# A change to a kernel

A Trainium2 kernel in raw Bass. Each change is traced through the code before it is run; then its result is given, and at the end why.

## The inputs

From the reference program:

~~~python
D_MODEL = 1024
BATCH = 1
SEQ = 512
DEPTH = 2
GRID_W = 64
MIX_WIDTH = 2 * D_MODEL
FOURIER_WIDTH = MIX_WIDTH // 2
N_FOURIER_GROUPS = 4
FOURIER_GROUP = FOURIER_WIDTH // N_FOURIER_GROUPS
ATTN_WIDTH = MIX_WIDTH - FOURIER_WIDTH
HEAD_DIM = 128
N_Q_HEADS = ATTN_WIDTH // HEAD_DIM
N_KV_HEADS = 2
Q_PER_KV = N_Q_HEADS // N_KV_HEADS
KV_WIDTH = N_KV_HEADS * HEAD_DIM
Q_BLOCK = 128
ROPE_THETA = 10000.0
ROPE_AXIS_DIM = HEAD_DIM // 2
RNN_WIDTH = MIX_WIDTH
N_RNN_BLOCKS = 16
RNN_BLOCK = RNN_WIDTH // N_RNN_BLOCKS
CONV_WIDTH = 4
CONV_LEFT = 2
RG_LRU_C = 8.0
NORM_EPS = 1e-6
EVEN_IN_WIDTH = 2 * FOURIER_WIDTH + ATTN_WIDTH + 2 * KV_WIDTH + ATTN_WIDTH
EVEN_SPLITS = (FOURIER_WIDTH,
               2 * FOURIER_WIDTH,
               2 * FOURIER_WIDTH + ATTN_WIDTH,
               2 * FOURIER_WIDTH + ATTN_WIDTH + KV_WIDTH,
               2 * FOURIER_WIDTH + ATTN_WIDTH + 2 * KV_WIDTH)
DEPTH_2 = 1
CHUNK = 64
EPS = 1e-6
GDN_HEADS = 8
GDN_DK = 128
def setup_inputs(seed=0):
    out = dict(first_inputs(seed))
    for name, value in second_inputs(seed + 1).items():
        if name != "x":
            out[name + "_2"] = value
    return out
def setup_inputs(seed=0):
    import zlib
    import numpy as np
    out = dict(_drawn_inputs(seed))
    spreads = {}
    factors = {'q_gain': 8.0,
     'k_gain': 4.675,
     'gate_a_b': 8.0,
     'gate_x_b': 5.785,
     'gdn_out_norm_w_2': 3.96,
     'hgrn_out_norm_w_2': 2.722,
     'norm_xattn_w_2': 5.196,
     'norm_mem_w_2': 5.15,
     'router_group_b_2': 64.0,
     'router_expert_b_2': 30.743,
     'final_norm_w_2': 7.628,
     'norm_ffn_w_2': 8.0}
    for name, (base, spread) in spreads.items():
        noise = np.random.default_rng([zlib.crc32(name.encode()), seed]).standard_normal(out[name].shape)
        drawn = base * np.exp(spread * noise) if base else spread * noise
        out[name] = jnp.asarray(drawn.astype(out[name].dtype))
    for name, factor in factors.items():
        out[name] = (out[name] * factor).astype(out[name].dtype)
    return out
~~~

## The kernel

This version passes the check below. Parts that the changes do not touch are left out, as marked.

~~~python
from contextlib import ExitStack
import numpy as np
import concourse.bass as bass
from concourse import mybir
F32 = mybir.dt.float32
F32R = mybir.dt.float32r
I32 = mybir.dt.int32
U32 = mybir.dt.uint32
ACT = mybir.ActivationFunctionType
ALU = mybir.AluOpType
AX = mybir.AxisListType
P = 128
SEQ = 512
NT = SEQ // P
D = 1024
KD = D // P
# ... lines 17 to 19 left out
GROUPS, GROUP = 4, 256
# ... lines 21 to 29 left out
NE = NG * EPG
FF = 512
BLK = 64
NRB = SEQ // BLK
OVER = 2 * SEQ // BLK - 1
BLOCKS = NE + OVER
RAW = 4
SPL = 2
UNIT = 4 * 512
def constants():
# ... lines 40 to 42 left out
    half = GROUP // 2
    out["c_dft_c"] = (np.concatenate([np.cos(ang)[:, :half + 1], np.sin(ang)[:, 1:half]], 1) / np.sqrt(GROUP)).astype(np.float32)
    s = np.arange(SEQ)
    half = SEQ // 2
    quarter = half // 2
    def turn(k, s):
        return 2.0 * np.pi * ((s[:, None] * k[None, :]) % SEQ) / SEQ
    even, odd = np.arange(0, half + 1, 2), np.arange(1, half, 2)
    low, up = np.arange(quarter), np.arange(1, quarter + 1)
# ... lines 52 to 62 left out
    same = lambda w: i // w == j // w
# ... lines 64 to 82 left out
def build(nc, io):
    ctx = ExitStack()
    sems = {}
    REUSED = {
# ... lines 87 to 118 left out
        "l2_var": ("qk_var", 1),
        "s_o": ("z_act", 18),
        "mg_hi": ("fw_hi", KD),
        "l2_sq": ("ix", 2 * RB),
        "l2_std": ("qk_std", 1),
        "g_act": ("lam_exp", 1),
        "g_ecum": ("lb_sig", 1),
        "s_ws": ("z_done", GROUPS),
        "s_ope": ("y_done", KD),
        "s_ds": ("fw_done", KD),
        "l2_ss": ("par_T", 4),
        "g_cum": ("gate_done", 4 * RB),
        "router_in": ("h_saved", 16),
        "last_in": ("h_back", 16),
        "late_in": ("dft_in", 96),
# ... lines 134 to 144 stand in the diff
        "hnT_pe": ("g_kvT", 2 * HEADS),
        "rt_taken": ("g_ready", 1),
        "rt_exp": ("l2_inv", 2),
        "rt_act": ("ab_act", 2),
        "summed": ("g_kv", 2 * HEADS),
        "g_intra": ("rg_a", 2 * RB),
        "g_decT": ("conv2_base", 3 * HEADS),
        "g_DT": ("conv_base", RB),
        "cum_out": ("rg_sqrt", 2 * RB // BATCH),
        "cum_saved": ("x_in1", 16),
        "cum_back": ("x_in2", 16),
        "l2_saved": ("x_in3", 16),
        "l2_back": ("x_in0", 16),
    }
    def after(name, n):
        return sem(name), (REUSED[name][1] + n if name in REUSED else n)
    def sem(name):
        if name in REUSED:
            name = REUSED[name][0]
        if name not in sems:
            sems[name] = ctx.enter_context(nc.semaphore(name))
        return sems[name]
    BASE = 16512
    cursor = [BASE]
    def place(name, shape, dtype=F32):
        n = int(np.prod(shape[1:])) * 4
        t = nc.alloc_sbuf_tensor_at(name, shape, dtype, offset=cursor[0])
# ... lines 172 to 181 left out
    def view(name, region, shape, dtype=F32, at=0):
        return nc.alloc_sbuf_tensor_at(name, shape, dtype, offset=regions + region * REG + at)
# ... lines 184 to 187 left out
    rope_at = cursor[0]
# ... lines 189 to 192 left out
    mark_a = place("mark_a", [P, 2])
# ... lines 194 to 196 left out
    psum = [ctx.enter_context(nc.psum_tensor(f"bank{b}", [P, 512], F32)) for b in range(8)]
    def dram(name, shape):
        return nc.dram_tensor(name, shape, F32, kind="Internal").ap()
    h_dram = dram("h_dram", [SEQ, D])
    hT_dram = nc.dram_tensor("hT_dram", [P, KD, SEQ], F32R, kind="Internal").ap()
    hn_dram = dram("hn_dram", [2 * SEQ + 1, D])
    r_dram = dram("r_dram", [SEQ, D])
    y_dram = dram("y_dram", [2 * SEQ + 1, D])
# ... lines 205 to 214 left out
    evac_total = {"A": 0, "D": 0}
    used_total = [0]
    def panel(srcs, evac, nj=4):
        us = [unit(s) for s in srcs]
        for u in us[:-1]:
            used_total[0] += 1
            u["free"] = ("unit_used", used_total[0])
        p = dict(units=[u["split"] for u in us], evac=evac, nj=nj, done=done_total[0], at=evac_total[evac])
        done_total[0] += nj
        evac_total[evac] += nj
        us[-1]["free"] = ("panel_done", done_total[0])
# ... lines 226 to 229 left out
    def two_panels(firsts, lasts, evac):
        us = [[unit(s) for s in srcs] for srcs in firsts]
        ends = [unit(s) for s in lasts]
        for u in us[0] + us[1]:
# ... lines 234 to 236 left out
        for head, end in zip(us, ends):
# ... lines 238 to 243 left out
    def wcol(w, c0, k0=0, rows=D):
# ... lines 245 to 249 left out
    C2 = [AB + 2 * HEADS + D * k for k in range(7)]
    pn = {}
    pn["f_in"] = [panel(wcol(even_in, c), "A") for c in (0, 512)]
    pn["f_gate"] = [panel(wcol(even_in, D + c), "A") for c in (0, 512)]
    pn["qkv"] = [panel(wcol(even_in, 2 * D + c), "A") for c in (0, 512, 1024)]
    pn["a_gate"] = [panel(wcol(even_in, 2 * D + 1536 + c), "A") for c in (0, 512)]
    pn["even_out"] = [panel(wcol(even_out, c, rows=2 * D), "D") for c in (0, 512)]
    pn["xr"], pn["r_gate"] = [], []
    for c in range(0, RNN, 512):
        pn["xr"] += [tall(odd_in, c, "D"), tall(odd_in, c + 256, "D")]
        pn["r_gate"] += [tall(odd_in, RNN + c, "A"), tall(odd_in, RNN + c + 256, "A")]
    oo = [wcol(odd_out, c, rows=RNN) for c in (0, 512)]
    pn["odd_out"] = two_panels([oo[0][:3], oo[1][:3]], [oo[0][3], oo[1][3]], "D")
    TALL = pn["xr"][0]
    OUT0 = panels[pn["odd_out"][0]]["units"][0]
    pn["qkv2"] = [tall(w2, c, "D") for c in range(0, AB, 256)]
    pn["og_a"] = [panel(wcol(w2, C2[0] + c), "A") for c in (0, 512)]
    pn["gate_a"] = [panel(wcol(w2, C2[5] + c), "A") for c in (0, 512)]
    pn["br_a"] = [panel(wcol(io["w_branch_a_2"][0], c), "D") for c in (0, 512)]
# ... lines 269 to 273 left out
    pn["br_b"] = [panel(wcol(io["w_branch_b_2"][0], c), "D") for c in (0, 512)]
    pn["mix_out"] = [panel(wcol(io["w_out_2"][0], c), "D") for c in (0, 512)]
    pn["xk"] = [panel(wcol(io["xattn_wkv_2"][0], c), "A") for c in (0, 512)]
    pn["xv"] = [panel(wcol(io["xattn_wkv_2"][0], D + c), "A", nj=MEM // P) for c in (0, 512)]
    pn["xq"] = [panel(wcol(io["xattn_wq_2"][0], c), "A") for c in (0, 512)]
    pn["xo"] = [panel(wcol(io["xattn_wo_2"][0], c), "D") for c in (0, 512)]
    resid = view("resid", 0, [P, NT, D])
    hT_hi, hT_lo = view("hT_hi", 1, [P, KD, SEQ], F32R), view("hT_lo", 2, [P, KD, SEQ], F32R)
    xs = view("xs", 3, [P, NT, D])
    prow = view("prow", 7, [P, 3, P], at=12288)
    normed = {"even": xs, "odd": view("xs_odd", 4, [P, NT, D]), "final": view("xs_final", 7, [P, NT, D]), "x": xs, "ffn": xs, "last": xs}
# ... lines 285 to 306 left out
    probs += [nc.alloc_sbuf_tensor_at(f"probs{2 + b}", [P, SEQ], F32, offset=rope_at + 2048 * b) for b in range(2)]
# ... lines 308 to 316 left out
    final_gain = view("final_gain", 3, [P, D])
# ... lines 318 to 334 left out
    og = view("og", 3, [P, NT, D])
# ... lines 336 to 342 left out
    hv = view("hv", 4, [P, NT, D])
# ... lines 344 to 348 left out
    mem_tok, mem_xs = view("mem_tok", 5, [P, MEM // P, D]), view("mem_xs", 5, [P, MEM // P, D], at=8192)
    memT_hi, memT_lo = view("memT_hi", 6, [P, KD, MEM], F32R), view("memT_lo", 6, [P, KD, MEM], F32R, at=8192)
    xqT, xkT = view("xqT", 3, [P, KD, SEQ]), view("xkT", 4, [P, KD, MEM])
    xv = view("xv", 4, [P, MEM // P, D], at=8192)
# ... lines 353 to 355 left out
    scan_mask = nc.alloc_sbuf_tensor_at("scan_mask", [P, SEQ], F32, offset=rope_at)
    out_norm = nc.alloc_sbuf_tensor_at("out_norm", [P, 2, HD], F32, offset=rope_at + 2048)
    gdn_par = nc.alloc_sbuf_tensor_at("gdn_par", [P, 2, HEADS], F32, offset=rope_at + 3072)
    hnT = view("hnT", 4, [P, KD, SEQ])
    ffn_gain = view("ffn_gain", 7, [P, D])
# ... lines 361 to 374 left out
    before = scratch("before", [P, NT + 1, NE])
# ... lines 376 to 386 left out
    tok_of = scratch("tok_of", [BLK, BLOCKS + 1], I32)
    over = scratch("over", [P, OVER + 1], I32)
    hot_r = view("hot_r", 5, [P, 2 * NT, BLK], at=6144)
    hot_b = view("hot_b", 5, [P, 2 * NT, BLOCKS + 1], at=4096)
    eraw = [raw[(len(units) + k) % RAW] for k in range(4)] + [view(f"eraw{k}", 2, [P, 4, 512], at=8192 * k) for k in range(2)]
    e_hi, e_lo = [], []
    for k in range(6):
        if k < 2:
            m = (len(split_of) + k) % SPL
            e_hi.append(w_hi[m])
            e_lo.append(w_lo[m])
        else:
            r = (1, 3, 4, 7)[k - 2]
            e_hi.append(view(f"e_hi{k}", r, [P, 4, 512], F32R))
            e_lo.append(view(f"e_lo{k}", r, [P, 4, 512], F32R, at=8192))
    xg = view("xg", 5, [BLK, D])
    bT = view("bT", 5, [P, KD, 2, BLK], F32R, at=4096)
    g_rows, u_rows = (view(n, 5, [P, FF // P, P], at=at) for n, at in (("g_rows", 8192), ("u_rows", 10240)))
    fold = view("fold", 5, [P, BLK], at=12288)
# ... lines 406 to 413 stand in the diff
    T0, T1, T2, T3 = 200, 232, 264, 296
    ABC, GG, BETA, NBETA, CUM, ECUM, EREST, SB, ELAST, PICK, DEC8 = 328, 392, 424, 456, 488, 520, 552, 584, 616, 648, 712
    qk_gain = small[:, ABC:ABC + 2 * HD].rearrange("p (k d) -> p k d", d=HD)
    def col(c, n=1):
        return small[:, c:c + n]
    def pcol(c, n=1):
        return par[:, c:c + n]
    def f32(ap):
        return ap.bitcast(F32)
    class Chain:
        def __init__(self, eng, name):
            self.eng, self.sem, self.n = eng, sem(name), 0
        def __call__(self, ins):
            self.n += 1
            ins.then_inc(self.sem, 1)
# ... lines 429 to 441 left out
    for k in range(RAW):
        slot = (len(units) + k) % RAW
        REUSED[f"e_in{k}"] = (f"raw_in{slot}", 16 * len(range(slot, len(units), RAW)))
# ... lines 445 to 471 left out
    def _(sp):
        x_rows = io["x"][0].rearrange("(t p) d -> p t d", p=P)
        def x_tiles(ts):
            for t in ts:
                sp.dma_start(resid[:, t], x_rows[:, t]).then_inc(sem(f"x_in{t}"), 16)
        sp.dma_start(ident, io["c_masks"][0]).then_inc(sem("first_in"), 16)
        sp.dma_start(prow[G_EVEN:G_EVEN + KD, 0], io["even_norm"][0].rearrange("(r p) -> r p", p=P)).then_inc(sem("first_in"), 16)
        x_tiles((0, 1))
        for u in units:
# ... lines 481 to 483 left out
            if n >= RAW:
                sp.wait_ge(sem("lo_done"), units[n - RAW]["split"] + 1)
# ... lines 486 to 488 left out
            sp.dma_start(dst, u["src"]).then_inc(sem(f"raw_in{s}"), 16)
# ... lines 490 to 495 left out
        def fetch(b, e, ks, first=False):
            for k in ks:
                if not first:
                    if k < 4:
                        sp.wait_ge(sem("gu_lo"), 4 * b + (k - 3))
                    else:
                        sp.wait_ge(sem("d_lo"), 2 * b + (k - 5))
                sp.dma_start(eraw[k][:], expert(e, k)).then_inc(sem(f"e_in{k}"), 16)
        GU, DN = range(4), (4, 5)
        for k in GU:
            u = units[len(units) - RAW + k]
            sp.wait_ge(sem("lo_done"), u["split"] + 1)
            fetch(0, 0, [k], True)
        together(sp, 20)
        fetch(0, 0, DN, True)
        fetch(1, 1, GU)
        with sp.Fori(1, NE - 1) as e:
            fetch(e + 1, e + 1, GU)
            fetch(e, e, DN)
        fetch(NE - 1, NE - 1, DN)
        together(sp, 23)
        n_over = sp.value_load(over[0:1, OVER:OVER + 1], min_val=0, max_val=OVER)
        with sp.If(n_over > 0):
            with sp.Fori(NE, BLOCKS) as b:
                e = sp.value_load(over[0:1, bass.ds(b - NE, 1)], min_val=0, max_val=NE - 1)
                fetch(b, e, GU)
                fetch(b, e, DN)
            sp.wait_ge(sem("y_saved"), 16 * BLOCKS)
# ... lines 524 to 530 stand in the diff
            sp.wait_ge(sem("norm_rows"), at_row("last", t))
            sp.dma_start(out[:, t], resid[:, t]).then_inc(sem("out_saved"), 16)
        sp.wait_ge(*after("out_saved", 16 * NT))
    def raw_arrived(eng, n):
        eng.wait_ge(sem(f"raw_in{n % RAW}"), 16 * (n // RAW + 1))
    @block.gpsimd
    def _(pool):
        def load(dst, src, name):
            pool.dma_start(dst, src).then_inc(sem(name), 16)
        def rows(r, k, src):
            n = src.shape[0]
            load(prow[r:r + n, k], src, "par_in")
        def vec(a):
            return a.rearrange("(r p) -> r p", p=P)
        rows(G_ODD, 0, vec(io["odd_norm"][0]))
        rows(G_MIX, 0, vec(io["norm_mix_w_2"][0]))
# ... lines 547 to 557 left out
        load(masks[:, 1:], io["c_masks"][1:].rearrange("k p n -> p k n"), "dft_in")
        load(tokid[:], io["c_tok"], "dft_in")
        load(dft_c[:], io["c_dft_c"].rearrange("(k p) n -> p k n", p=P), "dft_in")
        load(dft_s[:], io["c_dft_s"], "dft_in")
        load(dft_q[:], io["c_dft_q"], "dft_in")
        load(four_w[:], io["fourier_w"][0].rearrange("g (k p) e -> p (g k) e", p=P), "dft_in")
        load(rope[:], io["c_rope"].rearrange("r (t p) n -> p r t n", p=P), "rope_in")
        together(pool, 1)
        load(qk_gain[:, 0], io["q_gain"].to_broadcast([P, HD]), "gain_in")
        load(qk_gain[:, 1], io["k_gain"].to_broadcast([P, HD]), "gain_in")
        together(pool, 7)
        load(scan_mask[:], io["c_scan"], "late_in")
        load(out_norm[:, 0], io["gdn_out_norm_w_2"].to_broadcast([P, HD]), "late_in")
        load(out_norm[:, 1], io["hgrn_out_norm_w_2"].to_broadcast([P, HD]), "late_in")
        load(gdn_par[:, 0], io["gdn_a_log_2"].to_broadcast([P, HEADS]), "late_in")
        load(gdn_par[:, 1], io["gdn_dt_bias_2"].to_broadcast([P, HEADS]), "late_in")
        pool.wait_ge(sem("norm_rows"), at_row("odd", NT - 1))
        load(r_dram.rearrange("(t p) d -> p t d", p=P), resid[:], "resid_out")
        def gate_weights(blk):
            for g, w in enumerate(("gate_a_w", "gate_x_w")):
                load(gate_w[blk % 2][:, g], io[w][0][:, blk].rearrange("d c e -> c d e"), f"gates_in{blk % 2}")
# ... lines 579 to 588 left out
        load(resid[:], r_dram.rearrange("(t p) d -> p t d", p=P), "resid_back")
        load(final_gain[:], io["final_norm"].rearrange("(a d) -> a d", a=1).to_broadcast([P, D]), "final_in")
        pool.wait_ge(sem("norm_rows"), at_row("final", NT - 1))
        load(h_dram.rearrange("(t p) d -> p t d", p=P), resid[:], "h_saved")
        pool.wait_ge(sem("norm_lo"), feat_at["mix"] + KD)
        load(hT_dram, hT_lo[:], "hT_saved")
        pool.wait_ge(*after("h_saved", 16))
        load(w_ab[:], w2[:, AB:AB + 2 * HEADS].rearrange("(k p) n -> p k n", p=P), "w_ab_in")
# ... lines 597 to 604 left out
        for n in range(0, 2 * HEADS, 4):
# ... lines 606 to 608 left out
            for e in range(4):
                h, half = (n + e) // 2, e % 2
                q = qkvT[:, h, 256 * half:256 * half + 256].rearrange("p (c j) -> p c j", j=P)
# ... lines 612 to 621 left out
                part(e, nm16[e][:, 0], 3).then_inc(sem("g_M128"), 1)
        together(pool, 13)
        load(hT_lo[:], hT_dram, "hT_back")
        pool.wait_ge(sem("y_T"), 2 * KD)
        load(resid[:], h_dram.rearrange("(t p) d -> p t d", p=P), "h_back")
        last = panels[pn["br_b"][-1]]
        pool.wait_ge(sem("panel_done"), last["done"] + last["nj"])
        load(mem_tok[:], io["mem_2"][0].rearrange("(t p) d -> p t d", p=P), "mem_in")
        together(pool, 21)
        load(ffn_gain[:], io["norm_ffn_w_2"].to_broadcast([P, D]), "router_in")
        load(w_router[:, :, 0:NG], io["router_group_w_2"][0].rearrange("(k p) n -> p k n", p=P), "router_in")
        load(w_router[:, :, NG:], io["router_expert_w_2"][0].rearrange("(k p) n -> p k n", p=P), "router_in")
        load(b_router[:, 0:NG], io["router_group_b_2"].to_broadcast([P, NG]), "router_in")
        load(b_router[:, NG:], io["router_expert_b_2"].to_broadcast([P, NE]), "router_in")
        pool.wait_ge(sem("norm_rows"), at_row("ffn", NT - 1))
        hn_at = hn_dram[0:2 * SEQ].rearrange("(a t p) d -> p a t d", p=P, t=NT)
# ... lines 638 to 643 stand in the diff
                pool.wait_ge(sem("x_T"), b)
            pool.indirect_dma_start(out=xg[:], out_offset=None, in_=hn_dram,
                                    in_offset=bass.IndirectOffsetOnAxis(ap=tok_of[:, b:b + 1], axis=0),
# ... lines 647 to 654 stand in the diff
        pool.wait_ge(sem("xg_clear"), 1)
        for b in range(NE):
            gather(b)
            if b >= 3:
                scatter(b - 3)
        for b in range(NE - 3, NE):
            scatter(b)
        n_over = pool.value_load(over[0:1, OVER:OVER + 1], min_val=0, max_val=OVER)
        with pool.If(n_over > 0):
# ... lines 664 to 671 stand in the diff
        def stage(wait=True):
            stage_n[0] += 1
            if wait:
                together(pe, stage_n[0])
        def gemm(ps, act_in, feature, ntok=SEQ):
            for p in ps:
                pan = panels[p]
                if p >= 2:
                    old = panels[p - 2]
                    pe.wait_ge(sem("evac_act" if old["evac"] == "A" else "evac_dve"), old["at"] + old["nj"])
                for ui, m in enumerate(pan["units"]):
                    pe.wait_ge(sem("lo_done"), m + 1)
                    last_unit = ui == len(pan["units"]) - 1
                    wh, wl = w_hi[m % SPL], w_lo[m % SPL]
                    for j in range(pan["nj"]):
# ... lines 687 to 710 left out
        def norm(name, after_panels=None):
# ... lines 712 to 715 left out
            for half, p in enumerate(after_panels):
                pe.wait_ge(sem("evac_dve"), panels[p]["at"] + panels[p]["nj"])
                for t in range(NT - 1):
                    turn(name, t, range(4 * half, 4 * half + 4))
# ... lines 720 to 731 left out
        pe.wait_ge(sem("first_in"), 32)
# ... lines 733 to 779 left out
        pe.wait_ge(sem("y_mix"), 4)
        pe.wait_ge(sem("y_odd"), 4)
        gemm(pn["f_gate"][0:1], hT, True)
        pe.wait_ge(sem("y_mix"), KD)
# ... lines 784 to 944 left out
        def two(e, b, at, f, inc=None):
# ... lines 946 to 949 left out
        def two_T(e, b, at, f, inc=None):
# ... lines 951 to 1074 left out
        def branch(b, w_panels):
# ... lines 1076 to 1078 left out
            for half in range(2):
                last = panels[(pn["og_" + b] + gate)[1 + half]]
                pe.wait_ge(sem("evac_act"), last["at"] + last["nj"])
                for t in range(NT):
                    pe.wait_ge(sem("y_rows"), t + 1 + (NT if b == "b" else 0))
                    for f in range(4):
                        c = (4 * half + f) * P
                        tr = pe.transpose(psum[4 * (gate[1 - half] % 2) + f][:, t * P:t * P + P], o[:, t, c:c + P], ident)
# ... lines 1087 to 1203 left out
        first = 4 * (pn["xo"][0] % 2)
# ... lines 1205 to 1210 left out
        for half, p in enumerate(pn["xo"]):
            pe.wait_ge(sem("evac_dve"), panels[p]["at"] + panels[p]["nj"])
            for t in range(NT - 1):
                turn_ffn(t, range(4 * half, 4 * half + 4))
        turn_ffn(NT - 1, range(KD))
        pe.wait_ge(*after("router_in", 16 * 5))
        R = NG + NE
# ... lines 1218 to 1226 left out
        for n in range(2 * NT):
            mm = pe.matmul(psum[3][0:BLK, 0:BLOCKS + 1], hot_r[:, n], hot_b[:, n], start=n == 0, stop=n == 2 * NT - 1)
        mm.then_inc(sem("rt_pe"), 1)
        stage()
        def rows_T(b, first=False):
# ... lines 1232 to 1234 left out
            for f in range(KD):
                rows = xg[:, 512 * (f // 4) + f % 4:512 * (f // 4) + 512:4]
                out = psum[2][:, f * BLK:f * BLK + BLK]
                if f:
                    tr = pe.transpose(out, rows, ident[0:BLK, 0:BLK])
                else:
                    pe.matmul(out, rows, ident[0:BLK, 0:BLK], start=True, stop=True)
            tr.then_inc(sem("x_T"), 1)
        def gate_up(b, first=False):
            if not first:
                pe.wait_ge(sem("gu_out"), 2 * b)
            for u in range(4):
                if u == 0:
                    pe.wait_ge(sem("x_lo"), b + 1)
                pe.wait_ge(sem("gu_lo"), 4 * b + u + 1)
                for k in range(4):
                    f = 4 * (u % 2) + k
                    rows = bT[:, f].rearrange("p s r -> p (s r)")
                    pe.matmul(psum[u // 2][:], rows, e_hi[u][:, k], start=f == 0, stop=False)
                    mm = pe.matmul(psum[u // 2][:], rows, e_lo[u][:, k], start=False, stop=f == KD - 1)
                mm.then_inc(sem("gu_used"), 1)
        def acts_T(b, first=False):
            pe.wait_ge(sem("gu_out"), 2 * b + 2)
            if not first:
                pe.wait_ge(sem("e_prod"), b)
            for g, rows in enumerate((g_rows, u_rows)):
                for k in range(FF // P):
# ... lines 1262 to 1287 stand in the diff
            rows_T(e + 1)
# ... lines 1289 to 1297 stand in the diff
                rows_T(b)
                gate_up(b)
                acts_T(b)
                down(b)
    @block.scalar
    def _(act):
        stage_n = [0]
        next_hi = [0]
        def stage(wait=True):
            stage_n[0] += 1
            act.activation(mark_a[0:1, 0:1], mark_a[0:1, 1:2], ACT.Copy).then_inc(sem("act_stage"), 1)
            if wait:
                together(act, stage_n[0])
        def hi_to(m_end):
            while next_hi[0] < min(m_end, len(split_of)):
                m = next_hi[0]
# ... lines 1314 to 1319 left out
        def gemm(ps, evac, ahead=SPL):
# ... lines 1321 to 1326 left out
            if ahead:
# ... lines 1328 to 1330 left out
            hi_to(panels[ps[-1]]["units"][-1] + 1 + ahead)
# ... lines 1332 to 1337 left out
        def to(dst, func=ACT.Copy, **kw):
# ... lines 1339 to 1342 left out
        def root(name, t):
            act.wait_ge(sem("norm_var"), at_row(name, t))
            act.activation(col(RS + t), col(SS + t), ACT.Sqrt).then_inc(sem("norm_std"), 1)
# ... lines 1346 to 1351 left out
        def norm_T(name, g, hi, nt=NT):
            for f in range(KD):
                act.wait_ge(sem("norm_T"), feat_at[name] + (f | 1 if name == "mem" else f) + 1)
                bank = norm_bank(name, f)
                act.activation(hi[:, f], bank, ACT.Copy, scale=pcol(g + f)).then_inc(sem("norm_hi"), 1)
# ... lines 1357 to 1395 left out
        act.activation(col(ST, 40), col(ST, 40), ACT.Sqrt).then_inc(sem("qk_std"), 1)
# ... lines 1397 to 1431 left out
        gemm(pn["even_out"], None, ahead=1)
# ... lines 1433 to 1469 left out
        def roots(b):
            act.wait_ge(sem("rg_floor"), b + 1)
            quad = rt[:, BATCH * b % 8:BATCH * b % 8 + BATCH]
            act.activation(quad, quad, ACT.Sqrt).then_inc(sem("rg_sqrt"), 1)
# ... lines 1474 to 1477 left out
        first = panels[TALL]["units"][0]
# ... lines 1479 to 1550 left out
        def l2_root(a):
            act.wait_ge(*after("l2_var", a + 1))
            act.activation(l2_rows[a][:], l2_rows[a][:], ACT.Sqrt).then_inc(sem("l2_std"), 1)
# ... lines 1554 to 1563 left out
        def gbank(e, b, at=0, n=256):
# ... lines 1565 to 1631 left out
        for n in range(0, 2 * HEADS, 4):
# ... lines 1633 to 1655 left out
            for e in EE:
                act.wait_ge(sem("g_uwpe"), n + e + 1)
                h, half = (n + e) // 2, e % 2
                act.activation(u_tok[:, 2 * half:2 * half + 2, h], gbank(e, 1), ACT.Copy).then_inc(sem("g_uw"), 1)
                act.activation(qkvT[:, HEADS + h, 256 * half:256 * half + 256], psum[2 * e + 1][:, 256:512], ACT.Copy).then_inc(sem("g_uw"), 1)
# ... lines 1661 to 1668 left out
        def branch(b, w_panels):
            act.wait_ge(sem("o_var"), 1 + (1 if b == "b" else 0))
            act.activation(col(ST, 32), col(ST, 32), ACT.Sqrt).then_inc(sem("o_std"), 1)
# ... lines 1672 to 1674 left out
            gemm(gate[0:1], to(lambda x, j: dst[:, j], ACT.Sigmoid), ahead=1)
# ... lines 1676 to 1681 left out
            gemm(w_panels, None, ahead=SPL if b == "a" else 1)
# ... lines 1683 to 1726 left out
        gemm(pn["mix_out"], None, ahead=1)
# ... lines 1728 to 1765 left out
        def gu_hi(b, us, first=False):
            for u in us:
                act.wait_ge(*after(f"e_in{u}", 16 * b + 16))
                if not first:
                    act.wait_ge(sem("gu_used"), 4 * b + (u - 3))
                act.activation(e_hi[u][:], eraw[u][:], ACT.Copy).then_inc(sem("gu_hi"), 1)
        stage(wait=False)
        norm_rows("ffn", resid, added=pn["xo"][-1])
        for f in range(0, KD, 2):
            act.wait_ge(*after("hnT_pe", f + 1))
            act.activation(hnT[:, f], psum[(4 * (pn["xo"][0] % 2) + f) % 8][:], ACT.Copy).then_inc(sem("hnT_act"), 1)
        gu_hi(0, range(3), True)
        act.wait_ge(*after("rt_exp", 1))
        act.activation(logits[:, :, 0:NG], logits[:, :, 0:NG], ACT.Exp).then_inc(sem("rt_act"), 1)
        act.wait_ge(*after("rt_exp", 2))
        act.activation(weight[:, 1], weight[:, 1], ACT.Exp).then_inc(sem("rt_act"), 1)
        stage()
        def d_hi(b, u, first=False):
            act.wait_ge(*after(f"e_in{4 + u}", 16 * b + 16))
# ... lines 1785 to 1790 stand in the diff
                act.wait_ge(sem("h_T"), b)
            act.activation((g_rows, u_rows)[g][:], psum[g][:].rearrange("r (p k) -> r k p", k=FF // P),
                           ACT.Copy).then_inc(sem("gu_out"), 1)
        def silu_of_gate(b, first=False):
            act.wait_ge(sem("h_T"), b + 1)
            if not first:
                act.wait_ge(sem("e_prod"), b)
            act.activation(silu_g[:], psum[4][:, 0:256].rearrange("p (k r) -> p k r", r=BLK), ACT.Silu).then_inc(sem("e_silu"), 1)
        def x_hi(b, first=False):
            act.wait_ge(sem("x_T"), b + 1)
            if not first:
                act.wait_ge(sem("gu_used"), 4 * b)
            act.activation(bT[:, :, 0], psum[2][:].rearrange("p (k r) -> p k r", r=BLK), ACT.Copy).then_inc(sem("x_hi"), 1)
        def h_hi(b, first=False):
            act.wait_ge(sem("e_prod"), b + 1)
            if not first:
                act.wait_ge(sem("d_used"), 2 * b)
            act.activation(aT_hi[:], act_h[:], ACT.Copy).then_inc(sem("h_hi"), 1)
        def y_half(b, u, first=False):
            act.wait_ge(sem("d_used"), 2 * b + 2)
            if not first:
                act.wait_ge(sem("y_saved"), 16 * b)
            act.activation(y_rows[:, 512 * u:512 * u + 512], psum[5 + u][0:BLK], ACT.Copy).then_inc(sem("y_out"), 1)
        def step(e, y=True, first=False, ahead=True, last_first=False):
            if ahead:
                gu_hi(e + 1, (0,))
            gu_out(e, 0, first)
            if ahead:
                gu_hi(e + 1, (1, 2))
            gu_out(e, 1, first)
            if ahead:
                x_hi(e + 1)
                gu_hi(e + 1, (3,))
            d_hi(e, 0, first)
            if y:
                y_half(e - 1, 0, last_first)
                y_half(e - 1, 1, last_first)
            silu_of_gate(e, first)
            d_hi(e, 1, first)
            h_hi(e, first)
        act.wait_ge(sem("hn_saved"), 16 * 3)
        gu_hi(0, (3,), True)
        x_hi(0, True)
        step(0, y=False, first=True)
# ... lines 1835 to 1845 stand in the diff
                gu_out(b, 0)
                gu_out(b, 1)
                silu_of_gate(b)
                for u in range(2):
                    d_hi(b, u)
                h_hi(b)
# ... lines 1852 to 1857 stand in the diff
    @block.vector
    def _(dve):
        own = Chain(dve, "dve_own")
        stage_n = [0]
        next_lo = [0]
        def stage(wait=True):
            stage_n[0] += 1
            dve.memset(mark_d[0:1, 0:1], 0.0).then_inc(sem("dve_stage"), 1)
            if wait:
                together(dve, stage_n[0])
        def lo_to(m_end):
            while next_lo[0] < min(m_end, len(split_of)):
                m = next_lo[0]
                dve.wait_ge(sem("hi_done"), m + 1)
                dve.tensor_tensor(w_lo[m % SPL][:], raw[split_of[m] % RAW][:], f32(w_hi[m % SPL][:]),
                                  ALU.subtract).then_inc(sem("lo_done"), 1)
                next_lo[0] += 1
        def gemm(ps, evac, ahead=SPL, before_last=None, read_last=True):
# ... lines 1876 to 1881 left out
            if ahead:
# ... lines 1883 to 1887 left out
            lo_to(panels[ps[-1]]["units"][-1] + 1 + ahead)
# ... lines 1889 to 1899 left out
        def variance(name, t):
            dve.wait_ge(sem("norm_ss"), at_row(name, t))
            dve.tensor_scalar(col(SS + t), col(SS + t), 1.0 / D, EPS, ALU.mult, ALU.add).then_inc(sem("norm_var"), 1)
# ... lines 1903 to 1919 left out
        def norm_T(name, g, hi, lo, nt=NT):
            for f in range(KD):
                dve.wait_ge(sem("norm_hi"), feat_at[name] + (f | 1 if name == "mem" else f) + 1)
                bank = norm_bank(name, f)
                dve.scalar_tensor_tensor(lo[:, f], bank, pcol(g + f), f32(hi[:, f]), ALU.mult, ALU.subtract).then_inc(sem("norm_lo"), 1)
# ... lines 1925 to 1936 left out
        own(dve.memset(mark_a[:], 0.0))
# ... lines 1938 to 1947 left out
        def fold_pair(g):
# ... lines 1949 to 1952 left out
            own(dve.tensor_tensor(t[:, :, HS + 1:SEQ], x[:, :, 1:HS], x[:, :, SEQ - 1:HS:-1], ALU.subtract))
# ... lines 1954 to 1957 left out
            own(dve.tensor_tensor(x[:, :, Q:HS], t[:, :, 0:Q], t[:, :, HS:Q:-1], ALU.subtract))
            own(dve.tensor_tensor(x[:, :, HS:HS + Q - 1], t[:, :, HS + 1:HS + Q], t[:, :, SEQ - 1:HS + Q:-1], ALU.add))
            own(dve.tensor_tensor(x[:, :, HS + Q:SEQ - 1], t[:, :, HS + 1:HS + Q], t[:, :, SEQ - 1:HS + Q:-1], ALU.subtract))
# ... lines 1961 to 1965 left out
        gemm(pn["f_in"], None, ahead=1, before_last=first_folds)
# ... lines 1967 to 1973 left out
        for i in range(KD):
# ... lines 1975 to 1979 left out
            dve.tensor_tensor(ymixT[:, i, minus], even, odd, ALU.subtract)
            dve.tensor_copy(ymixT[:, i, 0:SEQ:HS], psum[i][:, 0:HS + 1:HS]).then_inc(sem("y_mix"), 1)
# ... lines 1982 to 1984 left out
        dve.tensor_tensor(col(T2, 8), pcol(LB, 8), pcol(LB + 8, 8), ALU.subtract).then_inc(sem("lb_diff"), 1)
# ... lines 1986 to 1997 left out
        for i in range(KD):
            dve.wait_ge(sem("fw_hi"), i + 1)
            dve.tensor_tensor(mixf_lo[:, i], fgate[:, i], f32(mixf_hi[:, i]), ALU.subtract)
# ... lines 2001 to 2039 left out
        def head_lo(h):
            dve.wait_ge(sem("at_hi"), h + 1)
            dve.tensor_tensor(mixa_lo[:, h], agate[:, h], f32(mixa_hi[:, h]), ALU.subtract)
# ... lines 2043 to 2058 left out
        gemm(pn["even_out"], add_to(resid), ahead=1, read_last=False)
# ... lines 2060 to 2095 left out
        def rnn_lo(k):
            dve.wait_ge(sem("rp_hi"), k + 1)
            dve.tensor_tensor(rp_lo[:, 4 * k:4 * k + 4], rgate[:, 4 * k:4 * k + 4], f32(rp_hi[:, 4 * k:4 * k + 4]),
                              ALU.subtract).then_inc(sem("rp_lo"), 1)
        first = panels[TALL]["units"][0]
# ... lines 2101 to 2199 left out
        def gbank(e, b, at=0):
# ... lines 2201 to 2227 left out
        for n in range(3 * HEADS // 2):
# ... lines 2229 to 2237 left out
            if n == 1:
                dve.wait_ge(sem("ab_hi"), 1)
                dve.tensor_tensor(wab_lo[:], w_ab[:], f32(wab_hi[:]), ALU.subtract).then_inc(sem("ab_lo"), 1)
# ... lines 2241 to 2301 left out
        for t in range(NT):
            s_in, s_out = gstate[t % 2], gstate[(t + 1) % 2]
            for hg in range(2):
                hs = slice(4 * hg, 4 * hg + 4)
                if t:
                    dve.wait_ge(*after("s_ws", 2 * (t - 1) + hg + 1))
                    dve.wait_ge(*after("s_ds", 2 * (t - 1) + hg + 1))
                    dve.tensor_tensor(vnew[:, hs], u_tok[:, t, hs], psum[hg][:].rearrange("p (h d) -> p h d", d=P),
                                      ALU.subtract).then_inc(sem("s_v"), 1)
# ... lines 2311 to 2325 left out
        def branch(b, w_panels):
# ... lines 2327 to 2344 left out
            for t in range(NT):
                dve.tensor_tensor(o[:, t], o[:, t], og[:, t].rearrange("p (h d) -> p h d", d=HD), ALU.mult).then_inc(sem("y_rows"), 1)
            gate = pn["gate_" + b]
            gemm(gate[0:1], None, ahead=1)
            for f in range(KD):
# ... lines 2350 to 2352 left out
                dve.tensor_tensor(y_lo[:, f], psum[4 * (gate[1 - f // 4] % 2) + f % 4][:], f32(y_hi[:, f]), ALU.subtract).then_inc(sem("y_lo"), 1)
# ... lines 2354 to 2356 left out
            else:
# ... lines 2358 to 2361 left out
                def merged_lo(k):
                    dve.wait_ge(*after("mg_hi", k + 1))
                    dve.tensor_tensor(mg_lo[:, 4 * k:4 * k + 4], merged[:, 4 * k:4 * k + 4], f32(mg_hi[:, 4 * k:4 * k + 4]),
                                      ALU.subtract).then_inc(sem("mg_lo"), 1)
                gemm(w_panels, evac, ahead=1, before_last=lambda: merged_lo(0))
# ... lines 2367 to 2372 left out
        def scale_keys(hs):
# ... lines 2374 to 2376 left out
            for h in hs:
# ... lines 2378 to 2383 left out
                dve.tensor_tensor(cum, col(T0 + 8 * h, 8).unsqueeze(2).to_broadcast([P, SEQ // QC, QC]), cum, ALU.subtract).then_inc(sem("h_d"), 1)
# ... lines 2385 to 2430 left out
        gemm(pn["mix_out"], add_to(resid), ahead=1)
# ... lines 2432 to 2445 left out
        def xhead_lo(h):
            for c in range(2):
                dve.wait_ge(*after("xa_hi", 2 * h + c + 1))
                dve.tensor_tensor(xo_lo[:, 2 * h + c], psum[6 + c][:], f32(xo_hi[:, 2 * h + c]),
                                  ALU.subtract).then_inc(sem("xa_lo"), 1)
# ... lines 2451 to 2463 left out
        def gu_lo(b, us):
            for u in us:
                dve.wait_ge(sem("gu_hi"), 4 * b + u + 1)
                dve.tensor_tensor(e_lo[u][:], eraw[u][:], f32(e_hi[u][:]), ALU.subtract).then_inc(sem("gu_lo"), 1)
# ... lines 2468 to 2474 left out
        for a in range(2):
            own(dve.tensor_scalar(slot_id[:, a * NT:a * NT + NT], tokid[:], float(a * SEQ - NOBODY), None, ALU.add))
            own(dve.tensor_scalar(steps[:, a], iota[:, 1:NRB], float(BLK), 0.5 - a, ALU.mult, ALU.add))
        own(dve.tensor_scalar(row_end[:], ident[:, BLK - 1:BLK], float(2 * SEQ - NOBODY), float(NOBODY), ALU.mult, ALU.add))
        own(dve.memset(before[:, 0], 0.0))
        own(dve.tensor_tensor(fold[:], ident[:, 0:BLK], ident[:, BLK:P], ALU.add))
# ... lines 2481 to 2483 left out
        R = NG + NE
# ... lines 2485 to 2504 left out
        dve.tensor_tensor(logits[:, :, 0:NG], logits[:, :, 0:NG], bc(g_max, NG), ALU.subtract).then_inc(sem("rt_exp"), 1)
# ... lines 2506 to 2508 left out
        dve.tensor_tensor(weight[:, 1], v2, v1, ALU.subtract).then_inc(sem("rt_exp"), 1)
# ... lines 2510 to 2517 left out
        pos, _, first, further, r = per_t[0:5]
# ... lines 2519 to 2543 left out
        own.link(dve.tensor_tensor(start[:], total[:], extra[:], ALU.subtract))
# ... lines 2545 to 2547 left out
        own(dve.scalar_tensor_tensor(r[:], further[:], float(-BLK), pos[:], ALU.mult, ALU.add))
        own.link(dve.tensor_tensor(first[:], first[:], further[:], ALU.add))
        own.link(dve.scalar_tensor_tensor(first[:], first[:], NE - 1.0, eid[:], ALU.add, ALU.subtract))
        own.link(dve.scalar_tensor_tensor(first[:], further[:], 0.5, first[:], ALU.is_gt, ALU.mult))
        own.link(dve.tensor_tensor(first[:], first[:], eid[:], ALU.add))
        for hot, ids, n in ((hot_r, r, BLK), (hot_b, first, BLOCKS + 1)):
# ... lines 2554 to 2564 left out
        own.link(dve.tensor_scalar(tok_of[:], psum[3][0:BLK, 0:BLOCKS + 1], float(NOBODY), row_end[0:BLK], ALU.add, ALU.min))
        stage()
        def d_lo(b, us):
            for u in us:
                dve.wait_ge(sem("d_hi"), 2 * b + u + 1)
                dve.tensor_tensor(e_lo[4 + u][:], eraw[4 + u][:], f32(e_hi[4 + u][:]), ALU.subtract).then_inc(sem("d_lo"), 1)
        def product(b, first=False):
            dve.wait_ge(sem("e_silu"), b + 1)
            if not first:
                dve.wait_ge(sem("h_lo"), b)
            dve.tensor_tensor(act_h[:], psum[4][:, 256:512].rearrange("p (k r) -> p k r", r=BLK), silu_g[:],
                              ALU.mult).then_inc(sem("e_prod"), 1)
        def x_lo(b):
            dve.wait_ge(sem("x_hi"), b + 1)
            dve.tensor_tensor(bT[:, :, 1], psum[2][:].rearrange("p (k r) -> p k r", r=BLK), f32(bT[:, :, 0]),
                              ALU.subtract).then_inc(sem("x_lo"), 1)
        def h_lo(b):
            dve.wait_ge(sem("h_hi"), b + 1)
            dve.tensor_tensor(aT_lo[:], act_h[:], f32(aT_hi[:]), ALU.subtract).then_inc(sem("h_lo"), 1)
        gu_lo(0, (3,))
        x_lo(0)
        gu_lo(1, (0, 1, 2))
        x_lo(1)
        gu_lo(1, (3,))
        d_lo(0, (0,))
        product(0, True)
        d_lo(0, (1,))
        h_lo(0)
        with dve.Fori(1, NE - 1) as e:
            gu_lo(e + 1, (0, 1, 2))
            x_lo(e + 1)
            gu_lo(e + 1, (3,))
            d_lo(e, (0,))
# ... lines 2598 to 2607 stand in the diff
                gu_lo(b, range(4))
                x_lo(b)
                product(b)
                d_lo(b, range(2))
                h_lo(b)
        stage()
        dve.wait_ge(*after("last_in", 16))
# ... lines 2615 to 2620 stand in the diff
INPUTS = ["x", "even_norm", "even_w_in", "fourier_w", "q_gain", "k_gain", "even_w_out", "odd_norm", "odd_w_in",
          "conv_w", "conv_b", "gate_a_w", "gate_a_b", "gate_x_w", "gate_x_b", "rglru_lambda", "odd_w_out", "final_norm",
          "mem_2", "norm_mix_w_2", "w_in_2", "conv_w_2", "gdn_a_log_2", "gdn_dt_bias_2", "gdn_out_norm_w_2",
          "hgrn_lb_2", "hgrn_out_norm_w_2", "w_branch_a_2", "w_branch_b_2", "w_out_2", "norm_xattn_w_2",
          "norm_mem_w_2", "xattn_wq_2", "xattn_wkv_2", "xattn_wo_2", "norm_ffn_w_2", "router_group_w_2",
          "router_group_b_2", "router_expert_w_2", "router_expert_b_2", "expert_w_gate_2", "expert_w_up_2",
          "expert_w_down_2", "final_norm_w_2"]
def kernel(**inputs):
    from concourse import bacc
    from concourse.bass_utils import run_bass_kernel_spmd
    nc = bacc.Bacc("TRN2", target_bir_lowering=False, num_devices=1)
    arrays = {name: np.ascontiguousarray(inputs[name]) for name in INPUTS}
    arrays.update(constants())
    io = {name: nc.dram_tensor(name, a.shape, mybir.dt.from_np(a.dtype), kind="ExternalInput").ap()
          for name, a in arrays.items()}
    io["out"] = nc.dram_tensor("out", (1, SEQ, D), F32, kind="ExternalOutput").ap()
# ... lines 2637 to 2639 left out
~~~

## The check

Each version is built for the chip and then run in the instruction-level simulator with its race detector on. The run must end, and the outputs must be finite and agree with the reference within bounds. A version can fail by a data race, a semaphore race, a deadlock, NaN or inf, wrong values, a read of memory that it has not written, or a refusal by the build. The simulator fills memory that was never written with NaN and refuses most reads of bytes that still belong to an earlier tile.

## Change 1, to the kernel above

~~~diff
--- before.py
+++ after.py
@@ -134,11 +134,13 @@
         "out_saved": ("x_in0", 64),
         "final_in": ("rope_in", 16),
         "picked0": ("x_in0", 48),
-        "picked2": ("x_in1", 32),
-        "picked3": ("x_in2", 32),
+        "picked1": ("x_in1", 32),
+        "picked2": ("x_in2", 32),
+        "picked3": ("h_saved", 96),
         "e_in4": ("x_in3", 48),
         "mem_in": ("gain_in", 32),
-        "picked1": ("first_in", 32),
+        "picked01": ("first_in", 32),
+        "y_part": ("y_mix", KD),
         "hnT_act": ("rg_tanh", 2 * RB),
         "hnT_dve": ("rg_prod", RB),
         "rt_pe": ("ab_done", 2),
@@ -406,8 +408,10 @@
     silu_g, act_h = view("silu_g", 5, [P, FF // P, BLK], at=12544), view("act_h", 5, [P, FF // P, BLK], at=13568)
     aT_hi, aT_lo = view("aT_hi", 6, [P, FF // P, BLK], F32R), view("aT_lo", 6, [P, FF // P, BLK], F32R, at=2048)
     y_rows = view("y_rows", 6, [BLK, D], at=4096)
+    aT_last = view("aT_hi_last", 6, [P, FF // P, BLK], F32R, at=1024), view("aT_lo_last", 6, [P, FF // P, BLK], F32R, at=3072)
+    y_last = view("y_rows_last", 5, [BLK, D], at=8192)
     picked = [view(f"picked{t}", 1 + t // 2, [P, 2, D], at=8192 * (t % 2)) for t in range(NT)]
-    last_gain = view("last_gain", 4, [P, D])
+    last_gain = nc.alloc_sbuf_tensor_at("last_gain", [P, D], F32, offset=rope_at)
     G_EVEN, G_ODD, G_MIX, G_X, G_MEM, CONV_B, LB, LAM = 0, 8, 16, 24, 32, 40, 56, 72
     CONV_W, GATE_AB, GATE_XB, CONV2 = PAR1, PAR1 + 64, PAR1 + 96, PAR2
     SS, RS, DECAY, HALF, LBC, OML, ST, SUMS = 0, 4, 8, 40, 72, 80, 96, 136
@@ -524,7 +528,9 @@
         together(sp, 24)
         sp.wait_ge(sem("y_saved"), 16 * NE)
         y_at = y_dram[0:2 * SEQ].rearrange("(a t p) d -> p t a d", p=P, t=NT)
-        for t in range(NT):
+        for a in range(2):
+            sp.dma_start(picked[0][:, a], y_at[:, 0, a]).then_inc(sem(("picked0", "picked01")[a]), 16)
+        for t in (1, 2):
             sp.dma_start(picked[t][:], y_at[:, t]).then_inc(sem(f"picked{t}"), 16)
         out = io["out"][0].rearrange("(t p) d -> p t d", p=P)
         for t in range(NT):
@@ -638,6 +644,7 @@
         for a in range(2):
             load(hn_at[:, a], xs[:], "hn_saved")
         load(hn_dram[2 * SEQ:], xs[0:1, 0], "hn_saved")
+        load(last_gain[:], io["final_norm_w_2"].rearrange("(a d) -> a d", a=1).to_broadcast([P, D]), "last_in")
         pool.memset(xg[:], 0.0).then_inc(sem("xg_clear"), 1)
         def gather(b):
             if b:
@@ -647,8 +654,10 @@
                                     bounds_check=2 * SEQ, oob_is_err=False).then_inc(sem("x_rows"), 16)
         def scatter(b):
             pool.wait_ge(sem("y_out"), 2 * b + 2)
+            if b == NE - 1:
+                pool.wait_ge(*after("y_part", 1))
             pool.indirect_dma_start(out=y_dram, out_offset=bass.IndirectOffsetOnAxis(ap=tok_of[:, b:b + 1], axis=0),
-                                    in_=y_rows[:], in_offset=None,
+                                    in_=(y_last if b == NE - 1 else y_rows)[:], in_offset=None,
                                     bounds_check=2 * SEQ, oob_is_err=False).then_inc(sem("y_saved"), 16)
         together(pool, 23)
         pool.wait_ge(sem("hn_saved"), 16 * 3)
@@ -664,8 +673,11 @@
             for b in range(NE, BLOCKS):
                 gather(b)
                 scatter(b)
+            pool.wait_ge(sem("y_saved"), 16 * BLOCKS)
         together(pool, 24)
-        load(last_gain[:], io["final_norm_w_2"].rearrange("(a d) -> a d", a=1).to_broadcast([P, D]), "last_in")
+        pool.wait_ge(sem("y_saved"), 16 * NE)
+        pool.wait_ge(*after("summed", 1))
+        load(picked[3][:], y_dram[0:2 * SEQ].rearrange("(a t p) d -> p t a d", p=P, t=NT)[:, 3], "picked3")
     @block.tensor
     def _(pe):
         stage_n = [0]
@@ -1262,26 +1274,33 @@
                     c = (g * (FF // P) + k) * BLK
                     tr = pe.matmul(psum[4][:, c:c + BLK], rows[:, k], fold[:], start=True, stop=True)
             tr.then_inc(sem("h_T"), 1)
-        def down(b, first=False):
-            pe.wait_ge(sem("h_lo"), b + 1)
-            if not first:
-                pe.wait_ge(sem("y_out"), 2 * b)
+        def down_unit(b, u, aT, hi, lo, banks):
+            pe.wait_ge(sem("d_lo"), 2 * b + u + 1)
+            for k in (2 * u, 2 * u + 1):
+                for half in range(2):
+                    out, w = psum[banks[half]][0:BLK], 2 * (k % 2) + half
+                    pe.matmul(out, aT[0][:, k], hi[:, w], start=k == 0, stop=False)
+                    pe.matmul(out, aT[0][:, k], lo[:, w], start=False, stop=False)
+                    mm = pe.matmul(out, aT[1][:, k], hi[:, w], start=False, stop=k == 3)
+            mm.then_inc(sem("d_used"), 1)
+        def down(b, us=range(2), first=False):
+            if 0 in us:
+                pe.wait_ge(sem("h_lo"), b + 1)
+                if not first:
+                    pe.wait_ge(sem("y_out"), 2 * b)
+            for u in us:
+                down_unit(b, u, (aT_hi, aT_lo), e_hi[4 + u], e_lo[4 + u], (5, 6))
+        def last_down():
+            pe.wait_ge(sem("h_lo"), NE)
             for u in range(2):
-                pe.wait_ge(sem("d_lo"), 2 * b + u + 1)
-                for k in (2 * u, 2 * u + 1):
-                    for half in range(2):
-                        out, w = psum[5 + half][0:BLK], 2 * (k % 2) + half
-                        pe.matmul(out, aT_hi[:, k], e_hi[4 + u][:, w], start=k == 0, stop=False)
-                        pe.matmul(out, aT_hi[:, k], e_lo[4 + u][:, w], start=False, stop=False)
-                        mm = pe.matmul(out, aT_lo[:, k], e_hi[4 + u][:, w], start=False, stop=k == 3)
-                mm.then_inc(sem("d_used"), 1)
+                down_unit(NE - 1, u, aT_last, e_hi[u], e_lo[u], (3, 7))
         rows_T(0, True)
         gate_up(0, True)
         rows_T(1)
         acts_T(0, True)
         gate_up(1)
         rows_T(2)
-        down(0, True)
+        down(0, first=True)
         acts_T(1)
         with pe.Fori(2, NE - 1) as e:
             gate_up(e)
@@ -1289,9 +1308,10 @@
             down(e - 1)
             acts_T(e)
         gate_up(NE - 1)
-        down(NE - 2)
+        down(NE - 2, (0,))
         acts_T(NE - 1)
-        down(NE - 1)
+        down(NE - 2, (1,))
+        last_down()
         n_over = pe.value_load(over[0:1, OVER:OVER + 1], min_val=0, max_val=OVER)
         with pe.If(n_over > 0):
             with pe.Fori(NE, BLOCKS) as b:
@@ -1785,6 +1805,10 @@
             if not first:
                 act.wait_ge(sem("d_used"), 2 * b + (u - 1))
             act.activation(e_hi[4 + u][:], eraw[4 + u][:], ACT.Copy).then_inc(sem("d_hi"), 1)
+        def last_d_hi(u):
+            act.wait_ge(*after(f"e_in{4 + u}", 16 * NE))
+            act.wait_ge(sem("gu_used"), 4 * NE - 3 + u)
+            act.activation(e_hi[u][:], eraw[4 + u][:], ACT.Copy).then_inc(sem("d_hi"), 1)
         def gu_out(b, g, first=False):
             act.wait_ge(sem("gu_used"), 4 * b + 2 * g + 2)
             if not first:
@@ -1835,11 +1859,21 @@
         step(1, last_first=True)
         with act.Fori(2, NE - 1) as e:
             step(e)
-        step(NE - 1, ahead=False)
+        gu_out(NE - 1, 0)
+        gu_out(NE - 1, 1)
+        last_d_hi(0)
+        silu_of_gate(NE - 1)
+        act.wait_ge(sem("e_prod"), NE)
+        act.activation(aT_last[0][:], act_h[:], ACT.Copy).then_inc(sem("h_hi"), 1)
+        last_d_hi(1)
         for u in range(2):
-            y_half(NE - 1, u)
+            y_half(NE - 2, u)
+        act.wait_ge(sem("d_used"), 2 * NE)
+        act.activation(y_last[:, 0:512], psum[3][0:BLK], ACT.Copy).then_inc(sem("y_out"), 2)
         n_over = act.value_load(over[0:1, OVER:OVER + 1], min_val=0, max_val=OVER)
         with act.If(n_over > 0):
+            act.wait_ge(sem("d_used"), 2 * NE)
+            act.wait_ge(sem("y_saved"), 16 * NE)
             with act.Fori(NE, BLOCKS) as b:
                 gu_hi(b, range(4))
                 x_hi(b)
@@ -1852,6 +1886,7 @@
                 for u in range(2):
                     y_half(b, u)
         stage()
+        act.activation(mark_a[0:1, 0:1], mark_a[0:1, 1:2], ACT.Sqrt)
         for t in range(NT):
             act.wait_ge(*after("summed", t + 1))
             norm_rows("last", resid, (t,))
@@ -2598,10 +2633,16 @@
             product(e)
             d_lo(e, (1,))
             h_lo(e)
-        d_lo(NE - 1, (0,))
+        def last_d_lo(u):
+            dve.wait_ge(sem("d_hi"), 2 * NE - 1 + u)
+            dve.tensor_tensor(e_lo[u][:], eraw[4 + u][:], f32(e_hi[u][:]), ALU.subtract).then_inc(sem("d_lo"), 1)
+        last_d_lo(0)
         product(NE - 1)
-        d_lo(NE - 1, (1,))
-        h_lo(NE - 1)
+        dve.wait_ge(sem("h_hi"), NE)
+        dve.tensor_tensor(aT_last[1][:], act_h[:], f32(aT_last[0][:]), ALU.subtract).then_inc(sem("h_lo"), 1)
+        last_d_lo(1)
+        dve.wait_ge(sem("d_used"), 2 * NE)
+        dve.tensor_copy(y_last[:, 512:], psum[7][0:BLK]).then_inc(sem("y_part"), 1)
         n_over = dve.value_load(over[0:1, OVER:OVER + 1], min_val=0, max_val=OVER)
         with dve.If(n_over > 0):
             with dve.Fori(NE, BLOCKS) as b:
@@ -2615,6 +2656,8 @@
         def sum_up(t):
             dve.wait_ge(*after(f"picked{t}", 16))
             own.link(dve.scalar_tensor_tensor(resid[:, t], picked[t][:, 0], weight[:, 0, t:t + 1], resid[:, t], ALU.mult, ALU.add))
+            if t == 0:
+                dve.wait_ge(*after("picked01", 16))
             dve.scalar_tensor_tensor(resid[:, t], picked[t][:, 1], weight[:, 1, t:t + 1], resid[:, t], ALU.mult, ALU.add).then_inc(sem("summed"), 1)
         norm_rows("last", resid, add=sum_up, rows=resid, gain=last_gain)
     ctx.close()
~~~

### Trace

1. Hunks in order.
 - Aliases: picked1 moves to x_in1, picked2 to x_in2, picked3 to h_saved at 96. New: picked01 on first_in at 32, y_part on y_mix at KD.
 - Buffers: `aT_last` in region 6 at 1024 and 3072, `y_last` in region 5 at 8192, `last_gain` at rope_at.
 - SP: picked0 is loaded in two halves, then picked1 and picked2.
 - Pool: the last_gain load moves earlier; scatter(NE-1) reads `y_last` after y_part; picked3 is loaded by Pool.
 - PE: down is split by unit; `last_down` uses e_hi/e_lo[0..1] and banks 3 and 7.
 - ACT: `last_d_hi`, the last steps reordered, `y_last` lower half, guards in the If, one Sqrt after the stage.
 - DVE: `last_d_lo`, `aT_last[1]`, `y_last` upper half with y_part, and a picked01 wait.

2. Semaphore counts. picked3: h_saved takes 16, then five router_in loads make 96, so the wait is 112, which only the new load reaches. picked1: x_in1 is 16 plus cum_saved 16, so 32, and the wait is 48. picked2 on x_in2 is the same with cum_back. picked01: first_in is 32 after two loads, and the wait is 48. y_part: y_mix is 8 after the `for i in range(KD)` copies, and the wait is 9. last_in is still h_back 32. out_saved starts at 64, which one picked0 half (48 + 16) still supplies. These counts close on the printed lines.

3. Does `last_gain` overwrite live data? It takes 4096 bytes at rope_at, over probs2/3, scan_mask, out_norm and gdn_par. Pool loads it after `pool.wait_ge(sem("norm_rows"), at_row("ffn", NT - 1))`, and the ffn norm follows the xo panels, hence attention and both branches. The scratch allocator's place is left out. On printed lines the old tenants are finished.

4. The last expert's weights. `last_d_hi(0)` waits gu_used >= 4*NE-3, exactly unit 0 of block NE-1 (4(NE-1)+1); `last_d_hi(1)` waits 4*NE-2. So e_hi[0] and e_hi[1] are no longer read by gate_up. e_in4/5 >= 16*NE is the NE-th fetch, and that fetch waits d_lo >= 2NE-3 and 2NE-2, so eraw[4..5] were already split for NE-2. `last_d_lo(u)` waits d_hi >= 2NE-1+u; e_lo[u] is free through the ACT wait. PE's d_lo thresholds 2NE-1 and 2NE match. Closed.

5. Could the new order deadlock? PE runs gate_up(NE-1), down unit 0 of NE-2 (h_lo >= NE-1, y_out >= 2NE-4), acts_T(NE-1) (gu_out >= 2NE, e_prod >= NE-1), unit 1 of NE-2, last_down. ACT runs both gu_out, last_d_hi(0), silu (h_T >= NE), waits e_prod NE, writes `aT_last[0]`, runs last_d_hi(1), y_half(NE-2) twice, waits d_used 2NE. DVE runs last_d_lo(0), product (e_silu NE), waits h_hi NE, writes `aT_last[1]`, runs last_d_lo(1), waits d_used 2NE. Each wait is met by something earlier on another queue. y_out goes 2NE-2, then +2 gives 2NE, which scatter(NE-1) needs. There is no cycle.

6. Banks and rows. last_down writes banks 3 and 7 at partitions 0:64; bank 3 was last read for tok_of before the stage, and the loop uses 0, 1, 2, 4, 5, 6. ACT reads 3 and DVE reads 7, so different banks. `aT_last` fills 1024..2047 and 3072..4095, beside aT_hi, aT_lo and y_rows from 4096. `y_last` fills 8192..12287 of region 5, exactly over g_rows and u_rows, whose last readers are acts_T(NE-1), issued before last_down; the Trainium skill page on PSUM says MATMULs start and complete in program order, so d_used 2NE covers them. fold starts at 12288. Clean.

7. Overflow path. gu_hi(NE) would overwrite e_hi[0] under last_down, but ACT first waits d_used >= 2*NE. gu_out(NE) would overwrite `y_last` under its scatter, but ACT also waits y_saved >= 16*NE, which follows y_part. down(NE) waits y_out >= 2NE, so banks 5 and 6 have been drained. Both guards do their job.

8. The tail loads. picked2 and picked3 overlay eraw[4..5], picked0 and picked1 overlay e_hi[2]/e_lo[2]; both issuers pass `together(..., 24)`. Pool's wait for summed 1 needs only picked0 and picked01 from SP, so it ends. y_dram is read after y_saved 16*NE, or 16*BLOCKS with overflow.

9. What did the removed `y_half(NE - 1, u)` carry? Its line `act.wait_ge(sem("y_saved"), 16 * b)` held y_out at 2NE back until scatter(NE-2) had landed, so every scatter was ordered after the one before. Now the `y_last` writers wait only for d_used 2NE, and scatter(NE-1) waits y_out 2NE and y_part. Nothing there waits y_saved >= 16*(NE-1). So scatter(NE-2), from y_rows, and scatter(NE-1), from `y_last`, can be in flight together.

10. Do the two write the same DRAM bytes? Real token rows are distinct. Empty slots come from `ALU.add, ALU.min` with `row_end`: partition 63 gets ident 1 times (2*SEQ - NOBODY) plus NOBODY, that is 2*SEQ = 1024; other partitions stay at NOBODY, dropped by the bounds check. Row 1024 exists in y_dram (`2 * SEQ + 1`) and passes bounds_check=2*SEQ. So every block with fewer than 64 tokens writes y_dram row 1024 from partition 63. With 1024 assignments spread over the experts, two part-full last blocks are the ordinary case.

11. Does the shared Pool queue order these writes? The Trainium skill page on DMA says two DMAs through the same engine or queue are not ordered in their writes, and that only the completion semaphore is. The row is a dump that the final sums never use, so values stay right; y_saved 16*NE still needs both scatters in full, so readers are safe. What remains is a write against a write on one DRAM row with nothing between.

12. Weighing. Counts, banks, reused weights and the overflow path close. The open point is the pair scatter(NE-2), scatter(NE-1) on y_dram row 2*SEQ, whose order went with the removed y_saved wait. A detector following semaphores should report it as a data race on any schedule; one that takes a single Pool queue as ordered would let the version through. The forecast is a data race, with moderate confidence.

Verdict before the run: it fails with a data race (chance of passing: 42 in 100).

### Result

The version failed with a data race.

~~~text
RaceCondition: Single-core race (core 0)
WRITE(y_dram) without proper synchronization with prior op WRITE(y_dram) that updates y_saved to 496, but this WRITE only waited on y_saved >= 480. Both are SDMA packets (numbered per (queue, engine) ring, over the whole run, in the order their producers registered them): prior is packet #137 on SWDGE queue 0 (qPoolDynamic) engine 15; current is packet #138 on SWDGE queue 0 (qPoolDynamic) engine 15: same ring (engine 15), but no packet from #137 up to (not including) #138 carries DMB or WB, and a bit on the later packet itself orders nothing before it. Remedy: DMB or WB on the earlier packet ( [cut]
Prior Instruction I-1288 :  PL DMACopy out=[dt.float32@y_dram_set:[[1024, 1025], [1, 1024]]] in=[dt.float32@y_rows_259_set:[[1024, 64], [1, 1024]], dt.int32@tok_of_236_set+30:[[48, 64], [1, 1]], R[Pool_val_1024_1286]] queue=qPoolDynamic mode=Copy oob_is_err=False cce_op=AluOpType.bypass single_packet=False ant_dge_precooked=False  update:S[y_saved]+=16
Current Instruction I-1293 :  PL DMACopy out=[dt.float32@y_dram_set:[[1024, 1025], [1, 1024]]] in=[dt.float32@y_rows_last_262_set:[[1024, 64], [1, 1024]], dt.int32@tok_of_236_set+31:[[48, 64], [1, 1]], R[Pool_val_1024_1291]] queue=qPoolDynamic mode=Copy oob_is_err=False cce_op=AluOpType.bypass single_packet=False ant_dge_precooked=False  update:S[y_saved]+=16
~~~

## Trying a fix

Step 9 (with 10 and 11) found this: 496 is the count scatter(NE-2) brings y_saved to, and 480, or 16 * (NE-2), is what scatter(NE-1) had waited for through y_half(NE-2). A repair supplies y_saved >= 16 * (NE-1) before the y_last scatter. The overflow scatters keep theirs.

~~~diff
--- before.py
+++ after.py
@@ -657,4 +657,5 @@
             if b == NE - 1:
                 pool.wait_ge(*after("y_part", 1))
+                pool.wait_ge(sem("y_saved"), 16 * b)
             pool.indirect_dma_start(out=y_dram, out_offset=bass.IndirectOffsetOnAxis(ap=tok_of[:, b:b + 1], axis=0),
                                     in_=(y_last if b == NE - 1 else y_rows)[:], in_offset=None,
~~~

Pool now waits for all of scatter(NE-2) before it issues scatter(NE-1), so the two writes to row 2*SEQ are ordered. Scatters up to NE-2 are issued earlier and supply exactly 16 * (NE-1), so the wait ends, and later increments follow it in Pool order. Both y_last halves are written without it. The remaining risk is a second fault in the moved tail loads or last_gain, whose old tenants rest partly on left-out lines. Chance of passing: 87 in 100.

The patched version passed the check.

The run confirms that the wait for 496 clears the race and that the moved tail loads and `last_gain` pass with it; the patched version was not run on a chip. It cures the fault and gives up the overlap of scatter(NE-2) with scatter(NE-1), while the separate `y_last` buffer stays. The same wait could stand in ACT before its `y_out` increment of 2. No hunk was tested alone.

## Why change 1 failed

The rule comes from the message and agrees with the Trainium skill page on DMA: two DMAs on one ring are not ordered in their writes, and a completion wait orders them. Before the change, `act.wait_ge(sem("y_saved"), 16 * b)` in `y_half(NE - 1, u)` held back the last `y_out`.

On a chip the two writes are unordered too, but if row 1024 is the only overlap, the outputs survive: `y_at` reads rows 0 to 1023, after both scatters (not run).

The trace in hindsight. The forecast was right. Step 9 decided it, by asking what wait left with `y_half(NE - 1, u)`. Steps 10 and 11 supplied the shared row and the lack of queue order; steps 9 and 11 hold. Recounted with NE = 32: `picked3` waits 112, `last_d_hi` waits 125 and 126, and `y_last` spans 8192 to 12287. Step 12 left open whether a single Pool queue counts as ordered; the message settles that for two writes it does not, even on one ring. Step 3 rested on left-out lines for the scratch space and the old tenants of `rope_at`; the patched version keeps that placement, so it survives this check. Step 10 assumed part-full blocks; the runs are consistent with it, but the message lists the whole of `y_dram` for both writes and does not show the row.

To carry over. When a double-buffered last step replaces a buffer-reuse wait, check whether that wait also ordered consecutive scatters into the same DRAM tensor, including a dump row that part-full blocks share.
